# Two-layer transformer mixing Fourier, dilated, differential, state-space and gated linear attention

A Trainium2 kernel in Tile, and a series of changes to it. Each change is traced through the code, then its result is given.

Activations stay in SBUF as eight [128, 512] tiles `x`, and the layers are unrolled by Python loops into one straight-line program. Weights arrive by DMA as "wr" tiles, are split by ScalarE and VectorE into a rounded high half "wh" and a remainder "wl", and `mm3` multiplies the halves on TensorE in three passes that accumulate in a PSUM bank. Intermediates live in 32 rotating "g" slots, a few wider "sb" slots and the "sw", "s", "xh" and "xl" tags, and PSUM results use eight one-bank "b" slots. In `mix`, projections, gates, attention steps and merges are interleaved so that the engines overlap. Tile derives all semaphores from the tile accesses and hands a slot on once the earlier tile's last reader is done.

## The inputs

The reference program's inputs, by name, type and shape:

~~~text
x: float32 [1, 512, 1024]
g_ffn1: float32 [2, 1024]
w_ffn1_gate: float32 [2, 1024, 2816]
w_ffn1_up: float32 [2, 1024, 2816]
w_ffn1_down: float32 [2, 2816, 1024]
g_mix: float32 [2, 1024]
w_in: float32 [2, 1024, 3712]
w_gate: float32 [2, 1024, 3072]
b_gate: float32 [2, 3072]
w_br_a: float32 [2, 1024, 1024]
w_br_b: float32 [2, 128, 1024]
w_br_c: float32 [2, 512, 1024]
w_out: float32 [2, 1024, 1024]
lam_q1: float32 [2, 64]
lam_k1: float32 [2, 64]
lam_q2: float32 [2, 64]
lam_k2: float32 [2, 64]
subln_g: float32 [2, 128]
rel_bias: float32 [32, 10]
g_ffn2: float32 [2, 1024]
w_ffn2_gate: float32 [2, 1024, 2816]
w_ffn2_up: float32 [2, 1024, 2816]
w_ffn2_down: float32 [2, 2816, 1024]
g_final: float32 [1024]
even_norm_g_2: float32 [1, 1024]
even_w_in_2: float32 [1, 1024, 5120]
sb_q_norm_g_2: float32 [1, 128]
sb_k_norm_g_2: float32 [1, 128]
s5_lambda_re_2: float32 [1, 32, 64]
s5_lambda_im_2: float32 [1, 32, 64]
s5_log_dt_2: float32 [1, 32]
s5_b_re_2: float32 [1, 32, 64, 16]
s5_b_im_2: float32 [1, 32, 64, 16]
s5_c_re_2: float32 [1, 32, 16, 64]
s5_c_im_2: float32 [1, 32, 16, 64]
s5_d_2: float32 [1, 32, 16]
s5_w_glu_2: float32 [1, 512, 512]
s5_b_glu_2: float32 [1, 512]
even_w_out_2: float32 [1, 1536, 1024]
odd_norm_g_2: float32 [1, 1024]
odd_w_in_2: float32 [1, 1024, 3088]
gla_w_gate_2: float32 [1, 16, 512]
gla_b_gate_2: float32 [1, 512]
gla_o_norm_g_2: float32 [1, 256]
odd_w_out_2: float32 [1, 1024, 1024]
~~~

## The kernel

This version passes the check below. Parts that the changes do not touch are left out, as marked.

~~~python
import math
from contextlib import ExitStack
import numpy as np
import concourse.bass as bass
import concourse.tile as tile
from concourse import mybir
F32 = mybir.dt.float32
F32R = mybir.dt.float32r
AF = mybir.ActivationFunctionType
ALU = mybir.AluOpType
AX = mybir.AxisListType
PSUM = bass.MemoryType.PSUM
DRAM = bass.MemoryType.DRAM
P = 128
S = 512
D = 1024
KD = D // P
D_FF = 2816
DEPTH = 2
EPS = 1e-6
E32 = float(np.float32(math.e))
E_REST = 1.0 - math.log(E32)
LAM_INIT = [0.8 - 0.6 * math.exp(-0.3 * l) for l in range(DEPTH)]
NEG = -8e30
PARAMS = [
# ... lines 26 to 30 left out
NPAR = sum(n for _, n in PARAMS)
NCONST = 256
def _bf(x):
    parts, rest = [], x
    for _ in range(3):
        m, e = math.frexp(rest)
        c = math.ldexp(round(m * 256), e - 8)
        parts.append(c)
        rest -= c
    return parts + [rest]
class Kern:
    def __init__(self, ctx, tc, ins, out, dbg=None):
        self.tc, self.nc, self.ins, self.out, self.dbg = tc, tc.nc, ins, out, dbg
        self.cp = ctx.enter_context(tc.tile_pool(name="cp", bufs=1))
        self.wp = ctx.enter_context(tc.tile_pool(name="wp", bufs=2))
        self.sp = ctx.enter_context(tc.tile_pool(name="sp", bufs=2))
        self.sm = ctx.enter_context(tc.tile_pool(name="sm", bufs=8))
        self.ps = ctx.enter_context(tc.tile_pool(name="ps", bufs=8, space=PSUM))
        self.dp = ctx.enter_context(tc.tile_pool(name="dp", bufs=1, space=DRAM))
        self.n = 0
    def nm(self, s):
        self.n += 1
        return f"{s}{self.n}"
    def g(self, dt=F32):
        return self.sp.tile([P, S], dt, tag="g", name=self.nm("g"), bufs=NG)
    def spare(self, tag, n, dt=F32):
        return self.sp.tile([P, S], dt, tag=tag, name=self.nm(tag), bufs=n)
    def side(self, i, dt=F32):
        return self.spare("sw", 6, dt) if i < 6 else self.spare("s", 2, dt)
    def big(self, dt=F32):
        return self.sp.tile([P, 1280], dt, tag="sb", name=self.nm("sb"), bufs=4)
    def bank(self):
        return self.ps.tile([P, 512], F32, tag="b", name=self.nm("b"))
    def tiny(self, w):
        return self.sm.tile([P, w], F32, tag=f"y{w}", name=self.nm("y"))
    def const(self, shape, name, dt=F32):
        return self.cp.tile(shape, dt, name=name)
    def split(self, src, hi=None, lo=None):
        hi = self.g(F32R) if hi is None else hi
        lo = self.g(F32R) if lo is None else lo
        self.nc.scalar.activation(hi, src, AF.Copy)
        self.nc.vector.tensor_tensor(out=lo, in0=src, in1=hi.bitcast(F32), op=ALU.subtract)
        return hi, lo
    def weights(self, src, k0=0, nk=None):
        nc = self.nc
        src = src[:, k0:k0 + nk, :] if nk is not None else src
        _, nk, n = src.shape
        raw = self.wp.tile([P, nk, n], F32, tag="wr", name=self.nm("wr"), bufs=2)
        nc.sync.dma_start(raw, src)
        hi = self.wp.tile([P, nk, n], F32R, tag="wh", name=self.nm("wh"))
        lo = self.wp.tile([P, nk, n], F32R, tag="wl", name=self.nm("wl"))
        for j in range(0, n, P):
            js = slice(j, j + P)
            nc.scalar.activation(hi[:, :, js], raw[:, :, js], AF.Copy)
            nc.vector.tensor_tensor(out=lo[:, :, js], in0=raw[:, :, js], in1=hi.bitcast(F32)[:, :, js],
                                    op=ALU.subtract)
        return hi, lo
    def weights7(self, src):
        nc = self.nc
        raw = self.wp.tile([P, KD, 256], F32, tag="wr", name=self.nm("wr"), bufs=2)
        nc.sync.dma_start(raw, src)
        hi = self.wp.tile([P, KD, 256], F32R, tag="wh", name=self.nm("wh")).rearrange("p k n -> p (k n)")
        lo = self.wp.tile([P, KD, 256], F32R, tag="wl", name=self.nm("wl")).rearrange("p k n -> p (k n)")
        h = KD // 2
        v3 = lambda t: t.rearrange("p (k n) -> p k n", n=P)
        a = {(i, j): raw[:, j * h:(j + 1) * h, i * P:(i + 1) * P] for i in range(2) for j in range(2)}
        at = [v3(hi[:, i * S:(i + 1) * S]) for i in range(4)], [v3(lo[:, i * S:(i + 1) * S]) for i in range(4)]
        def parts(x, i=None):
            o = (at[0][i], at[1][i]) if i is not None else (v3(self.spare("sw", 6, F32R)), v3(self.spare("sw", 6, F32R)))
            return self.split(x, *o)
        both = v3(hi[:, 0:2 * S]), v3(lo[:, 0:2 * S])
        self.split(raw[:, :, 0:P], *both)
        a11, a12 = [(at[0][i], at[1][i]) for i in range(2)]
        a22 = parts(a[1, 1], 2)
        s1, s2 = v3(self.spare("s", 2)), v3(self.spare("s", 2))
        self.tt(s1, a[1, 0], a[1, 1], ALU.add)
        p1 = parts(s1, 3)
        self.tt(s2, s1, a[0, 0], ALU.subtract)
        p2 = parts(s2)
        self.tt(s1, a[0, 0], a[1, 0], ALU.subtract)
        p3 = parts(s1)
        self.tt(s2, a[0, 1], s2, ALU.subtract)
        p4 = parts(s2)
        return {1: a11, 2: a12, 3: p4, 4: a22, 5: p1, 6: p2, 7: p3}
    def tokens7(self, xs, gcols):
# ... lines 116 to 121 left out
        out = {i: [] for i in range(1, 8)}
        def step(k):
            x0, x1 = self.spare("sw", 6), self.spare("sw", 6)
            ta, tb = self.spare("s", 2), self.spare("s", 2)
            self.act(x0, self.x[k], AF.Copy, scale=gcols[:, k:k + 1])
            self.act(x1, self.x[k + h], AF.Copy, scale=gcols[:, k + h:k + h + 1])
            t1, t2, t3, t4 = ta[:, 0:H], ta[:, H:], tb[:, 0:H], tb[:, H:]
            self.tt(t1, x0[:, H:], x0[:, 0:H], ALU.subtract)
            self.tt(t2, x1[:, H:], t1, ALU.subtract)
            self.tt(t3, x1[:, H:], x0[:, H:], ALU.subtract)
            self.tt(t4, t2, x1[:, 0:H], ALU.subtract)
            for n, (i, t) in enumerate(((4, t4), (5, t1), (6, t2), (7, t3))):
                out[i].append(self.split(t, room[2 * n][k], room[2 * n + 1][k]))
            cut = lambda a, c: tuple(t[:, c * H:(c + 1) * H] for t in a)
            out[1].append(cut(xs[k], 0))
            out[2].append(cut(xs[k + h], 0))
            out[3].append(cut(xs[k + h], 1))
        return out, [lambda k=k: step(k) for k in range(h)]
    def form_a7(self, w, x):
# ... lines 141 to 143 left out
        for n, i in enumerate((1, 2, 6, 7, 5, 4, 3)):
# ... lines 145 to 147 left out
            for k in range(KD // 2):
                self.mm3(p[i], (w[i][0][:, k, :], w[i][1][:, k, :]), x[i][k], k == 0, k == KD // 2 - 1)
        self.act(c11, p[1], AF.Copy)
        self.tt(c21, c11, p[6], ALU.add)
# ... lines 152 to 157 left out
        return o
    def mm3(self, out, l, r, start, stop):
        t = self.nc.tensor
        t.matmul(out, l[0], r[0], start=start, stop=False)
        t.matmul(out, l[0], r[1], start=False, stop=False)
        t.matmul(out, l[1], r[0], start=False, stop=stop)
    def mm(self, out, l, r, start=True, stop=True):
        self.nc.tensor.matmul(out, l, r, start=start, stop=stop)
    def form_a(self, w, j, xs, b=None):
        b = self.bank() if b is None else b
        js = slice(j * P, (j + 1) * P)
        for k, x in enumerate(xs):
            self.mm3(b, (w[0][:, k, js], w[1][:, k, js]), x, k == 0, k == len(xs) - 1)
        return b
    def form_a2(self, w, xs):
        b = [self.bank(), self.bank()]
        for k, x in enumerate(xs):
            for j in range(2):
                js = slice(j * P, (j + 1) * P)
                self.mm3(b[j], (w[0][:, k, js], w[1][:, k, js]), x, k == 0, k == len(xs) - 1)
        return b
    def form_a_late(self, w, xs, late=2):
        b, n = [self.bank(), self.bank()], len(xs)
        for ks in (range(n - late), range(n - late, n)):
            for j in range(2):
                js = slice(j * P, (j + 1) * P)
                for k in ks:
                    self.mm3(b[j], (w[0][:, k, js], w[1][:, k, js]), xs[k], k == 0, k == n - 1)
        return b
    def form_b(self, out, w, t, xs, start=True):
        ts = slice(t * P, (t + 1) * P)
        for k, x in enumerate(xs):
            self.mm3(out, (x[0][:, ts], x[1][:, ts]), (w[0][:, k, :], w[1][:, k, :]), start and k == 0,
                     k == len(xs) - 1)
    def tt(self, out, a, b, op, eng=None):
        return (eng or self.nc.vector).tensor_tensor(out=out, in0=a, in1=b, op=op)
    def ts(self, out, a, s1, op0, s2=None, op1=None, eng=None):
        kw = {} if op1 is None else {"op1": op1}
        return (eng or self.nc.vector).tensor_scalar(out=out, in0=a, scalar1=s1, scalar2=s2, op0=op0, **kw)
    def stt(self, out, a, s, b, op0, op1, eng=None):
        (eng or self.nc.vector).scalar_tensor_tensor(out=out, in0=a, scalar=s, in1=b, op0=op0, op1=op1)
    def act(self, out, a, f, **kw):
        self.nc.scalar.activation(out, a, f, **kw)
    def rsqrt(self, v, n):
        r = self.tiny(n)
        self.last = self.tt(r, v, self.mhalf.to_broadcast([P, n]), ALU.pow, self.nc.gpsimd)
        return r
    def expo(self, out, x, n):
        p, q = self.sm.tile([P, n], F32, tag=f"ex{n}", name=self.nm("ex"), bufs=1), \
            self.sm.tile([P, n], F32, tag=f"ey{n}", name=self.nm("ey"), bufs=1)
        self.tt(p, self.e32.to_broadcast([P, n]), x, ALU.pow, self.nc.gpsimd)
        self.ts(q, x, E_REST, ALU.mult, 1.0, ALU.add)
        self.tt(out, p, q, ALU.mult)
    def transpose(self, out, a):
        self.nc.tensor.transpose(out, a, self.ident)
    def setup(self):
        nc, ins = self.nc, self.ins
        self.x = [self.const([P, S], f"x{k}") for k in range(KD)]
        cols = self.const([P, NPAR], "par")
        nc.sync.dma_start(cols, ins["params"])
        warm = self.const([P, 1], "warm")
        nc.vector.memset(warm, 0.0)
        self.act(warm, warm, AF.Silu)
        raw, hi, lo = (self.wp.tile([P, KD, 256], dt, tag=t, name=self.nm(t), bufs=2)
                       for t, dt in (("wr", F32), ("wh", F32R), ("wl", F32R)))
        for k in range(KD):
            if k % 2 == 0:
                ks = slice(k, k + 2)
                nc.sync.dma_start(raw[:, ks, :], ins["w_ffn1_gate"][0][0][:, ks, :])
                self.split(raw[:, ks, :], hi[:, ks, :], lo[:, ks, :])
            nc.sync.dma_start(self.x[k], ins["x"][k])
        self.first = hi, lo
        self.par, at = {}, 0
        for name, n in PARAMS:
            self.par[name] = cols[:, at:at + n]
            at += n
        cc = self.const([P, NCONST], "cc")
# ... lines 235 to 243 left out
        nc.vector.memset(self.nones, -1.0)
        self.ts(self.ntri, self.tri, -1.0, ALU.mult)
        self.bglu = self.const([P, 4], "bglu")
        self.ts(self.bglu, self.par["s5_b_glu_2"], 0.5, ALU.mult)
        self.bh = self.const([P, 48], "bh")
        self.ts(self.bh, self.par["b_gate"], 0.5, ALU.mult)
    def norm_start(self, gcols):
        xs = []
        for k in range(KD):
            hi = self.sp.tile([P, S], F32R, tag="xh", name=self.nm("xh"), bufs=KD)
            lo = self.sp.tile([P, S], F32R, tag="xl", name=self.nm("xl"), bufs=KD)
            gc = gcols[:, k:k + 1]
            self.act(hi, self.x[k], AF.Copy, scale=gc)
            self.stt(lo, self.x[k], gc, hi.bitcast(F32), ALU.mult, ALU.subtract)
            xs.append((hi, lo))
        return xs
    def squares(self, gcols=None):
        acc = None
        for k in range(KD):
# ... lines 263 to 265 left out
            else:
                self.act(q, self.x[k], AF.Square, scale=gcols[:, k:k + 1])
            if acc is not None:
                self.tt(q, q, acc, ALU.add)
            acc = q
        return acc
    def col_sums(self, acc):
        b = self.bank()
        for t in range(4):
            self.mm(b[:, t:t + 1], acc[:, t * P:(t + 1) * P], self.ones[:, 0:1])
        return b[:, 0:4]
    def rms(self, ss, n, width, eps):
        ms = self.tiny(n)
        self.ts(ms, ss, 1.0 / width, ALU.mult, eps, ALU.add)
        return self.rsqrt(ms, n)
    def diag(self, rcol):
        dg = self.g()
        for t in range(4):
            self.ts(dg[:, t * P:(t + 1) * P], self.ident, rcol[:, t:t + 1], ALU.mult)
        return dg
# ... lines 286 to 292 left out
    def ffn(self, gcols, wg, wu, wd, ups, extra=(), start=False):
# ... lines 294 to 296 left out
        R = None
# ... lines 298 to 363 left out
    def biases(self):
        self.tb = self.dp.tile([10, 1024], F32, name="tb")
# ... lines 366 to 372 left out
    def short_biases(self):
        nc = self.nc
        self.bias12 = self.g().rearrange("p (h g k) -> p h g k", h=2, g=2)
        for gi in range(2):
            for h in range(2):
                w = self.toeplitz(2 + 2 * gi + h, 0, 4, 509)
                nc.gpsimd.tensor_copy(self.bias12[:, h, gi, :], w[:, ::4])
    def toeplitz(self, row, at, step, n):
        w = self.g()
        first = 511 - at - (n - 1)
        base = self.tb[row:row + 1, first:first + 1]
        self.nc.scalar.dma_start(w[:, 0:n], bass.AP(tensor=base.tensor, offset=base.offset, ap=[[step, P], [1, n]]))
        return w[:, 0:n][:, ::-1]
# ... lines 386 to 412 left out
    def softmax_logits(self, b, bias, n, m):
        e = self.g()
        self.nc.vector.tensor_tensor_reduce(out=e[:, 0:n], in0=b, in1=bias, op0=ALU.add, op1=ALU.max, scale=0.125,
                                            scalar=-3e38, accum_out=m)
        return e
    def form_b_pair(self, w, t, xs, rcol, out):
        b = self.bank()
        for i in range(2):
            self.form_b(b[:, i * 256:(i + 1) * 256], w, t + i, xs)
        for i in range(2):
            self.act(out(i), b[:, i * 256:(i + 1) * 256], AF.Copy, scale=rcol[:, t + i:t + i + 1])
# ... lines 424 to 432 left out
    def stacked(self, q, k):
        out = []
        for h in range(2):
            r, o = slice(h * 64, (h + 1) * 64), slice((1 - h) * 64, (2 - h) * 64)
            z, hi, lo = self.g(F32R), self.g(F32R), self.g(F32R)
            self.act(hi[r, :], k[r, :], AF.Copy)
            self.tt(lo[r, :], k[r, :], hi.bitcast(F32)[r, :], ALU.subtract)
            self.nc.sync.dma_start(hi.bitcast(F32)[o, :], hi.bitcast(F32)[r, :])
            self.nc.sync.dma_start(lo.bitcast(F32)[o, :], lo.bitcast(F32)[r, :])
            self.act(z[r, :], q[r, :], AF.Copy)
            self.tt(z[o, :], q[r, :], z.bitcast(F32)[r, :], ALU.subtract)
            out.append((z, hi, lo))
        return out
    def stacked_product(self, b, qk, qs):
        z, hi, lo = qk
        self.mm(b, z[:, qs], hi, True, False)
        self.mm(b, z[:, qs], lo, False, True)
    def diff_steps(self, l, qk, v, yc):
        nc = self.nc
        st = {}
        def scores(h, qb):
            qs = slice(qb * P, (qb + 1) * P)
            bias = self.toeplitz(6 + h, -P * qb, 1, S)
            m, s, rs, nm, f = self.tiny(2), self.tiny(2), self.tiny(2), self.tiny(2), self.tiny(1)
            e = []
            for i in range(2):
                b = self.bank()
                self.stacked_product(b, qk[h][i], qs)
                e.append(self.softmax_logits(b, bias, S, m[:, i:i + 1]))
            self.ts(nm, m, -1.0, ALU.mult)
            for i in range(2):
                self.act(e[i], e[i], AF.Exp, bias=nm[:, i:i + 1], accum_out=s[:, i:i + 1])
            nc.vector.reciprocal(rs, s)
            self.stt(f, s[:, 0:1], self.nlam[:, l:l + 1], rs[:, 1:2], ALU.mult, ALU.mult)
            if qb == 0:
                st[h] = (self.tiny(4), self.tiny(4), self.bank())
            nc.vector.tensor_copy(st[h][0][:, qb:qb + 1], rs[:, 0:1])
            self.stt(e[0], e[1], f, e[0], ALU.mult, ALU.add)
            st[h, qb] = e[0]
        def turn(h, qb):
            b = self.bank()
            for kt in range(4):
                self.transpose(b[:, kt * P:(kt + 1) * P], st[h, qb][:, kt * P:(kt + 1) * P])
            aT = self.g()
            self.act(aT, b, AF.Copy)
            st[h, qb] = aT
        def values(h, qb):
            r0, ss, bo = st[h]
            qs = slice(qb * P, (qb + 1) * P)
            for kt in range(4):
                self.mm(bo[:, qs], st[h, qb][:, kt * P:(kt + 1) * P], v[kt][:, h * P:(h + 1) * P], kt == 0, kt == 3)
            jk = self.g()
            self.act(jk[:, 0:P], bo[:, qs], AF.Square, scale=r0[:, qb:qb + 1], accum_out=ss[:, qb:qb + 1])
            if qb == 3:
                rr = self.rms(ss, 4, P, 1e-5)
                f4 = self.tiny(4)
                self.tt(f4, rr, r0, ALU.mult)
                y = self.g()
                for q in range(4):
                    q_ = slice(q * P, (q + 1) * P)
                    self.act(y[:, q_], bo[:, q_], AF.Copy, scale=f4[:, q:q + 1])
                st[h] = y
        def finish(h):
            y = st[h]
            b = self.bank()
            for qb in range(4):
                qs = slice(qb * P, (qb + 1) * P)
                self.transpose(b[:, qs], y[:, qs])
            hi, lo = self.g(F32R), self.g(F32R)
            self.act(hi, b, AF.Copy, scale=self.sg[:, l:l + 1])
            self.stt(lo, b, self.sg[:, l:l + 1], hi.bitcast(F32), ALU.mult, ALU.subtract)
            yc.append((hi, lo))
        return scores, turn, values, finish
# ... lines 506 to 529 left out
    def dil_steps(self, l, q, k, v, yb):
# ... lines 531 to 534 left out
        def scores(bl, h):
# ... lines 536 to 540 left out
            for gi in (1, 2):
                self.mm(b1[:, (gi - 1) * P:gi * P], q[gi][h][:, qs], k[gi][:, qs])
            e0 = self.softmax_logits(b0, bias, S, m[:, 0:1])
            e1 = self.softmax_logits(b1[:, 0:256], self.bias12[:, h].rearrange("p g k -> p (g k)"), 256, m[:, 1:2])
            self.ts(nm, m[:, 0:1], m[:, 1:2], ALU.max, -1.0, ALU.mult)
            self.act(e0, e0, AF.Exp, bias=nm, accum_out=s[:, 0:1])
            self.act(e1[:, 0:256], e1[:, 0:256], AF.Exp, bias=nm, accum_out=s[:, 1:2])
            self.tt(t, s[:, 0:1], s[:, 1:2], ALU.add)
            nc.vector.reciprocal(rs, t)
# ... lines 550 to 561 left out
        def values(bl, h):
            p0, p1, rs = st[bl, h]
            if h == 0:
                st[bl] = self.g()
            bo = self.bank()
            o = h * 64
            for kt in range(4):
                self.mm(bo[:, 0:64], p0[:, kt * P:(kt + 1) * P], v[0][:, kt * P + o:kt * P + o + 64], kt == 0, False)
            for gi in range(2):
                self.mm(bo[:, 0:64], p1[:, gi * P:(gi + 1) * P], v[1 + gi][:, bl * P + o:bl * P + o + 64], False,
                        gi == 1)
            self.act(st[bl][:, o:o + 64], bo[:, 0:64], AF.Copy, scale=rs)
        def finish():
            yT = self.bank()
            for bl in range(4):
                self.transpose(yT[:, bl * P:(bl + 1) * P], st[bl][:, 0:P])
            hi, lo = self.g(F32R), self.g(F32R)
            self.act(perm(hi), blocked(yT), AF.Copy)
            self.tt(perm(lo), blocked(yT), perm(hi.bitcast(F32)), ALU.subtract)
            yb.append((hi, lo))
        return scores, turn, values, finish
    def fourier_steps(self, l, xs, rcol, ya):
        st = {}
        def project(c):
            w = self.weights(self.ins["w_in_a"][l][c])
            a = [self.g(), self.g()]
            for t in range(0, 4, 2):
                self.form_b_pair(w, t, xs, rcol, lambda i: a[t // 2][:, i * 256:(i + 1) * 256])
            parts = []
            for op in (ALU.add, ALU.subtract):
                s = self.g()
                self.tt(s, a[0], a[1], op)
                parts.append(self.split(s))
            st[c] = parts
        def sequence(c):
            sh, sl = self.ft_seq
            parts, out = st[c], []
            for gi in range(2):
                pe, po = self.bank(), self.bank()
                for par, b in ((0, pe), (1, po)):
                    for k in range(2):
                        cs = slice(k * 256 + gi * P, k * 256 + gi * P + P)
                        at = slice(par * 256, par * 256 + 256)
                        self.mm3(b[:, 0:256], (parts[par][0][:, cs], parts[par][1][:, cs]),
                                 (sh[k][:, at], sl[k][:, at]), k == 0, k == 1)
                hi, lo = self.g(F32R), self.g(F32R)
                for b, at, ds in ((pe, 0, slice(0, 129)), (po, 0, slice(129, 385)), (pe, 129, slice(385, 512))):
                    src = b[:, at:at + ds.stop - ds.start]
                    self.split(src, hi[:, ds], lo[:, ds])
                out.append((hi, lo))
            st[c] = out
        def channels(c):
            ch, cl = self.ft_ch
            for hi, lo in st[c]:
                bu, bv = self.bank(), self.bank()
                for b, at, n, cs in ((bu, 0, 258, slice(0, P)), (bv, 256, 256, slice(P, 2 * P))):
                    self.mm3(b[:, 0:n], (ch[:, cs], cl[:, cs]), (hi[:, at:at + n], lo[:, at:at + n]), True, True)
                u, y = self.g(), self.g()
                self.act(u[:, 0:257], bu[:, 0:257], AF.Copy)
                self.act(y[:, 0:257:256], bu[:, 0:129:128], AF.Copy)
                ve, vo = bv[:, 129:256], bv[:, 1:129]
                self.tt(y[:, 2:256:2], u[:, 1:128], ve, ALU.subtract)
                self.tt(y[:, 1:256:2], u[:, 129:257], vo, ALU.subtract)
                self.tt(y[:, 510:256:-2], u[:, 1:128], ve, ALU.add)
                self.tt(y[:, 511:256:-2], u[:, 129:257], vo, ALU.add)
                ya.append(self.split(y))
        return project, sequence, channels
    def mix(self, l):
        nc, ins = self.nc, self.ins
        w_in = ins["w_in"][l]
        self.short_biases()
        xs = self.norm_start(self.par["g_mix"][:, l * KD:(l + 1) * KD])
        cT, qk, v, yc = [], {}, [], []
        dq, dk, dv, yb, ya = [], [], [], [], []
        held, th = {}, {}
        def chunk(key, src):
            if key not in held:
                held.clear()
                held[key] = self.weights(src)
            return held[key]
        def dil(n):
            w = chunk(("d", n // 2), w_in[6 + n // 2] if n < 8 else ins["w_in_vb"][l])
            return self.form_a(w, n % 2, xs)
        def diff(n):
            b = self.form_a(chunk(("c", n // 2), w_in[n // 2]), n % 2, xs)
            t = self.g()
            self.tt(t, b, R, ALU.mult)
            cT.append(t)
        def gate(i, n):
            w = chunk(("g", i, n // 2), ins["w_gate"][l][i * 4 + n // 2])
            b = self.form_a(w, n % 2, xs)
            t = self.side(n) if i == 1 else self.g()
            self.tt(t, b, R, ALU.mult)
            at = l * 24 + i * 8 + n
            self.act(t, t, AF.Tanh, scale=0.5, bias=self.bh[:, at:at + 1])
            th[i, n] = t
        merged = [None] * KD
        ws = {}
        def branch(i, c, w_br):
            if (i, c) not in ws and c < KD // 2:
                ws[i, c] = self.weights(w_br[l][c])
        def branch_b():
            for c in range(2):
                raw = self.g()
                nc.sync.dma_start(raw, ins["w_br_b"][l][c][:, 0, :])
                hi, lo = self.split(raw)
                for i in range(2):
                    ws[1, 2 * c + i] = [t[:, i * 256:(i + 1) * 256].rearrange("p (k n) -> p k n", k=1) for t in (hi, lo)]
        def merge(i, n, ys, w_br=None):
            if w_br is not None:
                branch(i, n // 2, w_br)
                if n % 2 == 1:
# ... lines 674 to 688 left out
        R = self.rows(rcol)
# ... lines 690 to 692 left out
        self.dil_values(dv)
        scores, turn, values, fin = self.dil_steps(l, dq, dk, dv, yb)
        todo = [(bl, h) for bl in range(4) for h in range(2)]
        for i in range(9):
            if i < 8:
                scores(*todo[i])
            if i > 0:
                turn(*todo[i - 1])
            if i < 7:
                diff(i + 1)
            elif i == 7:
                v = [t[:, at:at + S] for t in (self.big(), self.big()) for at in (0, S)]
                w = chunk(("v", 0), w_in[4])
                self.form_b_pair(w, 0, xs, rcol, lambda i: v[i][:, 0:256])
            else:
                self.form_b_pair(w, 2, xs, rcol, lambda i: v[2 + i][:, 0:256])
            if i > 0:
                values(*todo[i - 1])
            if i == 6:
                qk[0] = self.stacked(cT[4], cT[0])
        w = chunk(("v", 1), w_in[5])
        self.form_b_pair(w, 0, xs, rcol, lambda i: v[i][:, 256:512])
        fin()
        branch_b()
        self.form_b_pair(w, 2, xs, rcol, lambda i: v[2 + i][:, 256:512])
        scores, turn, values, finish = self.diff_steps(l, qk, v, yc)
        todo = [(h, qb) for h in range(4) for qb in range(4)]
        project, sequence, channels = self.fourier_steps(l, xs, rcol, ya)
        for i in range(18):
            if i < 16:
                scores(*todo[i])
            if i > 1:
                turn(*todo[i - 2])
            if i < 8:
                gate(1, i)
            elif i < 16:
                gate(2, i - 8)
            else:
                project(i - 16)
            if 0 < i < 9:
                merge(1, i - 1, yb)
            if i > 1:
                values(*todo[i - 2])
                if i > 2 and todo[i - 3][1] == 3:
                    finish(todo[i - 3][0])
            if i == 15:
                self.dft()
            if i % 4 == 0 and i < 12:
                qk[i // 4 + 1] = self.stacked(cT[4 + i // 4 + 1], cT[i // 4 + 1])
        sequence(0)
        gate(0, 0)
        finish(3)
        branch(2, 0, ins["w_br_c"])
        gate(0, 1)
        for n in range(KD):
            merge(2, n, yc, ins["w_br_c"])
        channels(0)
        project(2)
        sequence(1)
        gate(0, 2)
        channels(1)
        project(3)
        sequence(2)
        gate(0, 3)
        channels(2)
        gate(0, 4)
        sequence(3)
        gate(0, 5)
        channels(3)
        for n in range(KD):
            if n + 6 < KD:
                gate(0, n + 6)
            merge(0, n, ya, ins["w_br_a"])
        ms = [self.split(m) for m in merged]
        for c in range(KD // 2):
            w = self.weights(ins["w_out"][l][c])
            for j in range(2):
                b = self.form_a(w, j, ms)
                n = 2 * c + j
                self.stt(self.x[n], b, 0.5, self.x[n], ALU.mult, ALU.add)
    def s5_setup(self):
        nc, ins = self.nc, self.ins
        re, im, ldt = (self.par[f"s5_{n}_2"] for n in ("lambda_re", "lambda_im", "log_dt"))
        keep, work, used = self.g(), self.g(), [0, 0]
        def A(n, w=16):
            i = 1 if n in ("s5th", "s5kk", "s5t2") else 0 if n in ("s5cn", "s5sn") else 2
            if i == 2:
                return self.tiny(w)
            used[i] += w
            return (keep, work)[i][:, used[i] - w:used[i]]
        dt, ar, ai, r = A("s5dt"), A("s5ar"), A("s5ai"), A("s5r")
        self.expo(dt, ldt, 16)
        self.tt(ar, re, dt, ALU.mult)
        self.tt(ai, im, dt, ALU.mult)
        self.expo(r, ar, 16)
        self.s5_r = self.const([P, 16], "s5_r")
        nc.vector.tensor_copy(self.s5_r, r)
        W = 9 * 16
        th, kk = A("s5th", W), A("s5kk", W)
        for j in range(9):
            self.ts(th[:, j * 16:(j + 1) * 16], ai, float(2 ** j), ALU.mult)
        self.ts(kk, th, 1.0 / (2.0 * math.pi), ALU.mult, 12582912.0, ALU.add)
        self.ts(kk, kk, -12582912.0, ALU.add)
        for c in _bf(2.0 * math.pi):
            self.stt(th, kk, -c, th, ALU.mult, ALU.add)
        self.ts(th, th, 0.5, ALU.mult)
        t2, s, c = A("s5t2", W), A("s5s", W), A("s5c", W)
        self.tt(t2, th, th, ALU.mult)
# ... lines 801 to 865 left out
        self.s5_store = [[self.dp.tile([P, S], F32, name=f"s5_{n}{q}") for n in ("vr", "vi", "cs")]
                         for q in range(4)]
        self.s5_cst, self.s5_kst = ([self.dp.tile([P, 1024], F32, name=f"s5_{n}{q}") for q in range(4)]
                                    for n in ("cst", "kst"))
        self.s5_pad = [self.dp.tile([P, 256], F32, name=f"s5_pad{q}") for q in range(4)]
        self.s5_us, self.s5_ys = ([self.dp.tile([P, S], F32, name=f"s5_{n}{q}") for q in range(4)]
                                  for n in ("us", "ys"))
    def s5_keep(self):
        self.s5_kept = self.dp.tile([3, P, S], F32, name="s5_kept")
        for i, t in enumerate((self.s5_cs, self.s5_both, self.s5_pow)):
            n = S if i == 1 else 288
            self.nc.gpsimd.dma_start(self.s5_kept[i][:, 0:n], t[:, 0:n])
# ... lines 878 to 893 left out
        def powers(first):
            return [st["a"][:, i * 36 + first * 4:i * 36 + (first + 8) * 4].rearrange("p (e j) -> p j e", j=4)
                    .rearrange("p j (e c) -> p j e c", c=1).to_broadcast([P, 4, 8, 16]) for i in range(2)]
        def product(x, y, op):
            o, t = self.g(), self.g()
            self.tt(v4(o), x[0], y[0], ALU.mult)
            self.tt(v4(t), x[1], y[1], ALU.mult)
            self.tt(o, o, t, op)
            return o
# ... lines 903 to 932 left out
        def inputs(i):
            if i == 0:
                st["x"] = []
            bb = [over(b) for b in st["b"]]
            st["x"].append(product(powers(1), bb, ALU.subtract) if i == 0 else product(powers(1), bb[::-1], ALU.add))
# ... lines 938 to 944 left out
        def shifted():
            for e in range(8):
                src = self.s5_pad[q][:, 16 + 16 * e:144 + 16 * e].rearrange("(g c) m -> c g m", g=8)
                gp.dma_start(self.s5_kst[q][e * 16:(e + 1) * 16, :].rearrange("c (g m) -> c g m", g=8), src)
        def both(*fs):
            return lambda: [f() for f in fs]
# ... lines 951 to 955 left out
        def start():
            a = st["a"] = self.g()
            for i in range(2):
                gp.dma_start(a[:, i * 48:(i + 1) * 48].rearrange("p (k j) -> p k j", j=8),
                             self.s5_kept[0][:, i * 144 + 48:i * 144 + 144].rearrange("p (k j) -> p k j", j=16)
                             [:, :, 8 * q2:8 * q2 + 8])
# ... lines 962 to 979 left out
        def store():
            for h in range(2):
                for i in range(2):
                    gp.dma_start(self.s5_store[2 * q2 + h][2][:, i * 256:(i + 1) * 256],
                                 st["t"][i][:, h * 256:(h + 1) * 256])
# ... lines 985 to 1003 left out
        def feed(q):
            up = self.g()
            self.act(up.rearrange("p (k b) -> p k b", k=8), us[q].rearrange("p (b k) -> p k b", k=8), AF.Copy)
            nc.sync.dma_start(self.s5_us[q], up)
# ... lines 1008 to 1079 left out
        def strict(t, at, fill):
            nc.gpsimd.affine_select(out=t[:, at:at + P], in_=t[:, at:at + P], pattern=[[1, P]], base=0,
                                    channel_multiplier=-1, compare_op=ALU.is_gt, fill=fill)
# ... lines 1083 to 1120 left out
        def values(h):
            z, v = st[h], heads[h][2]
            bo = self.bank()
            for i, (m, at) in enumerate(where):
                n = S - i * P
                self.mm(bo[:, i * P:], v[i], z[:, m * S + at:m * S + at + n], i == 0, i == 3)
            o = self.side(h)
            self.nc.vector.tensor_copy(o, bo)
            st[h] = o
        def gated(h, sz):
            o = st.pop(h)
            self.tt(o, o, sz, ALU.mult)
            oa.append(o)
        return logits, sums, values, gated
    def qk_half(self, w, t, xs, rcol, st):
# ... lines 1136 to 1148 left out
        for i in range(4):
            for h in range(2):
                v = a[i // 2][:, (i % 2) * 256 + h * P:(i % 2) * 256 + (h + 1) * P]
                self.ts(v, v, r[:, 2 * i + h:2 * i + h + 1], ALU.mult)
    def qk_turn(self, st, gcol, scale):
        a, out = st["a"], []
        for h in range(2):
# ... lines 1156 to 1162 left out
    def even(self):
# ... lines 1164 to 1193 left out
        def silu_unit(w, j):
            b = self.form_a(w, j, xs)
            s = self.g()
            self.tt(s, b, R, ALU.mult)
            self.act(s, s, AF.Silu)
            return s
# ... lines 1200 to 1266 left out
        ob = []
        os_ = [self.split(o) for o in oa[:4]]
        for c in range(2):
            w = self.weights(ins["s5_w_glu"][c])
            for j in range(2):
                n = 2 * c + j
                b = self.form_a(w, j, yp)
                th = self.g()
                self.act(th, b, AF.Tanh, scale=0.5, bias=self.bglu[:, n:n + 1])
                self.stt(th, th, 1.0, ys[n], ALU.add, ALU.mult)
                self.stt(th, th, 0.5, ob_s[n], ALU.mult, ALU.mult)
                ob.append(self.split(th, *(self.sp.tile([P, S], F32R, tag=t, name=self.nm(t), bufs=KD) for t in ("xh", "xl"))))
        os_ += [self.split(o) for o in oa[4:]] + [None] + ob
        banks, ws = [], {}
        def part(n, ks, first, last):
            if n % 2 == 0 and first:
                ws[n // 2] = [self.weights(ins["even_w_out"][n // 2], k, 6) for k in (6, 0)][::-1]
            if first:
                banks.append(self.bank())
            js = slice((n % 2) * P, (n % 2 + 1) * P)
            for k in ks:
                w = ws[n // 2][k // 6]
                self.mm3(banks[n], (w[0][:, k % 6, js], w[1][:, k % 6, js]), os_[k], first and k == ks[0],
                         last and k == ks[-1])
        sums(7)
        ks = [8, 9, 10, 11, 0, 1, 2, 3, 4, 5, 6]
        part(0, ks, True, False)
        values(7)
        gated(7, sz.pop(7))
        os_[7] = self.split(oa[7])
        part(1, ks, True, False)
        for n in range(KD):
            part(n, [7] if n < 2 else ks + [7], n >= 2, True)
            self.tt(self.x[n], banks[n], self.x[n], ALU.add)
    def odd(self):
        nc, ins = self.nc, self.ins
        gp = nc.gpsimd
        xs = self.norm_start(self.par["odd_norm_g_2"])
        w_in = ins["odd_w_in"]
        raw = self.wp.tile([P, KD, P], F32, tag="wr", name=self.nm("wr"), bufs=2)
        gp.memset(raw, 0.0)
        nc.sync.dma_start(raw[:, :, 0:16], ins["odd_w_r"])
        w = (self.wp.tile([P, KD, P], F32R, tag="wh", name=self.nm("wh")),
             self.wp.tile([P, KD, P], F32R, tag="wl", name=self.nm("wl")))
        self.split(raw, *w)
        wgt = self.g()
        gp.memset(wgt, 0.0)
        nc.scalar.dma_start(wgt[0:16, :], ins["gla_w_gate"])
        step = self.g()
        gp.memset(step, 1.0)
        gp.memset(step[:, 0:512:64], 0.0)
        acc = self.squares()
        br = self.form_a(w, 0, xs)
        w = self.weights(w_in[0])
        bq = [self.form_a(w, 0, xs)]
        rcol = self.const([P, 4], "rco")
        nc.vector.tensor_copy(rcol, self.rms(self.col_sums(acc), 4, D, EPS))
        bq.append(self.form_a(w, 1, xs))
        R = self.rows(rcol)
# ... lines 1326 to 1328 left out
        def scaled(b, i=None):
            t = self.g() if i is None else self.side(i)
            self.tt(t, b, R, ALU.mult)
            return t
        def decay(h):
            b = self.bank()
            self.mm(b, wgt[:, h * P:(h + 1) * P], r)
            a, e = self.g(), self.g()
            self.ts(a, b, self.par["gla_b_gate_2"][:, h:h + 1], ALU.add)
            self.act(e, a, AF.Abs)
            self.act(e, e, AF.Exp, scale=-1.0)
            cum.append((a, e))
        def decay_sum(h):
            a, e = cum[h]
            self.act(e, e, AF.Ln, bias=1.0)
            self.stt(a, a, 0.0, e, ALU.min, ALU.subtract)
            self.ts(a, a, 1.0 / 16.0, ALU.mult)
            nc.vector.tensor_tensor_scan(out=a, data0=step, data1=a, initial=0.0, op0=ALU.mult, op1=ALU.add)
            cum[h] = a
        def queries(h):
# ... lines 1349 to 1486 left out
    def dump(self):
        for k in range(KD):
            self.nc.sync.dma_start(self.out[k], self.x[k])
NG = 32
UP7 = [(3, 4, 6, 7, 9, 10)] * 4
def nothing():
    pass
def build(tc, ins, out, upto=99, first=0):
    with ExitStack() as ctx:
        K = Kern(ctx, tc, ins, out)
# ... lines 1497 to 1522 left out
        K.dump()
def _chunks(w, cols=256):
    *b, k, n = w.shape
    r = len(b)
    w = w.reshape(*b, k // P, P, n // cols, cols)
    return np.ascontiguousarray(w.transpose(*range(r), r + 2, r + 1, r, r + 3))
def _cols(v):
    return v.reshape(-1, P).T
def _consts():
# ... lines 1532 to 1549 left out
    ev, od = np.arange(129) * 2, np.arange(128) * 2 + 1
    seq = np.concatenate([np.cos(ang(ev, 512)), np.sin(ang(ev[1:128], 512)), np.cos(ang(od, 512)),
                          np.sin(ang(od, 512))], 1)
    seq = seq.astype(np.float32).reshape(2, P, S).transpose(1, 0, 2)
    c = np.arange(P)
    a = 2.0 * np.pi * ((c[:, None] * c[None, :]) % P) / P
    chan = (np.concatenate([np.cos(a), np.sin(a)], 1) / 256.0).astype(np.float32)
    return {"c_mats": mats, "c_bucket": oh, "c_group": group, "c_dft": np.ascontiguousarray(seq), "c_chan": chan}
def layout(inputs):
# ... lines 1559 to 1561 left out
    for name, n in PARAMS:
        v = f[name]
        if name in ("s5_lambda_re_2", "s5_lambda_im_2"):
            v = v[0].reshape(16, P)
        elif name == "s5_log_dt_2":
            v = np.repeat(v[0], 64).reshape(16, P)
        p.append(_cols(v))
    d["params"] = np.ascontiguousarray(np.concatenate(p, axis=1))
    for name in ("w_ffn1_gate", "w_ffn1_up", "w_ffn1_down", "w_ffn2_gate", "w_ffn2_up", "w_ffn2_down", "w_gate",
                 "w_br_a", "w_br_c", "w_out"):
        d[name] = _chunks(f[name])
    d["w_br_b"] = _chunks(f["w_br_b"], 512)
    w = f["w_in"]
    d["w_in_a"] = _chunks(w[:, :, 0:1024])
    order = np.concatenate([w[:, :, 2688:3200], w[:, :, 2176:2688], w[:, :, 3200:3712], w[:, :, 1024:2048]], axis=2)
    d["w_in"] = _chunks(order)
    d["w_in_vb"] = _chunks(w[:, :, 2048:2176], P)[:, 0]
    d["rel_bias"] = f["rel_bias"]
    lam = np.stack([f["lam_q1"], f["lam_k1"], f["lam_q2"], f["lam_k2"]], axis=1)
    d["lam_v"] = lam.reshape(1, 512)
    d["even_w_in"] = _chunks(f["even_w_in_2"][0])
    d["even_w_out"] = _chunks(f["even_w_out_2"][0])
    d["s5_w_glu"] = _chunks(f["s5_w_glu_2"][0])
    w = f["odd_w_in_2"][0]
    d["odd_w_in"] = _chunks(w[:, 0:3072])
    d["odd_w_r"] = _chunks(w[:, 3072:3088], 16)[0]
    d["odd_w_out"] = _chunks(f["odd_w_out_2"][0])
    d["gla_w_gate"] = f["gla_w_gate_2"][0]
    for n in ("s5_b_re", "s5_b_im"):
# ... lines 1591 to 1597 left out
def kernel(**inputs):
    import concourse.bacc as bacc
    from concourse.bass_utils import run_bass_kernel_spmd
    nc = bacc.Bacc("TRN2", target_bir_lowering=False, num_devices=1)
    arrays = layout(inputs)
    ins = {k: nc.dram_tensor(f"in_{k}", v.shape, mybir.dt.from_np(v.dtype), kind="ExternalInput").ap()
           for k, v in arrays.items()}
    out = nc.dram_tensor("out_y", (KD, P, S), F32, kind="ExternalOutput").ap()
    with tile.TileContext(nc) as tc:
        build(tc, ins, out)
    r = run_bass_kernel_spmd(nc, [{f"in_{k}": v for k, v in arrays.items()}], core_ids=[0])
# ... lines 1609 to 1611 left out
~~~

## The check

Each version is built for the chip and then run in the instruction-level simulator with its race detector on. The run must end, and the outputs must be finite and agree with the reference within bounds. A version can fail by a data race (a PSUM bank conflict among them), a semaphore race, a deadlock, NaN or inf, wrong values, a read of memory that it has not written, or a refusal by the build. The simulator fills memory that was never written with NaN and refuses most reads of bytes that still belong to an earlier tile. Tile gives a tile its slot at its first write; tiles of one tag take their slots in the order in which the code first writes them, while other ready work may be reordered; a deadlock over slots is found when the kernel is built.

## Change 1, to the kernel above

~~~diff
--- before.py
+++ after.py
@@ -44,6 +44,8 @@
         self.cp = ctx.enter_context(tc.tile_pool(name="cp", bufs=1))
         self.wp = ctx.enter_context(tc.tile_pool(name="wp", bufs=2))
         self.sp = ctx.enter_context(tc.tile_pool(name="sp", bufs=2))
+        self.pp = ctx.enter_context(tc.tile_pool(name="pp", bufs=1))
+        self.lp = ctx.enter_context(tc.tile_pool(name="lp", bufs=2))
         self.sm = ctx.enter_context(tc.tile_pool(name="sm", bufs=8))
         self.ps = ctx.enter_context(tc.tile_pool(name="ps", bufs=8, space=PSUM))
         self.dp = ctx.enter_context(tc.tile_pool(name="dp", bufs=1, space=DRAM))
@@ -71,6 +73,9 @@
         self.nc.scalar.activation(hi, src, AF.Copy)
         self.nc.vector.tensor_tensor(out=lo, in0=src, in1=hi.bitcast(F32), op=ALU.subtract)
         return hi, lo
+    def low(self, nk, n):
+        t = self.lp.tile([P, KD * 256], F32R, tag="wl", name=self.nm("wl"))
+        return t[:, 0:nk * n].rearrange("p (k n) -> p k n", n=n)
     def weights(self, src, k0=0, nk=None):
         nc = self.nc
         src = src[:, k0:k0 + nk, :] if nk is not None else src
@@ -78,7 +83,7 @@
         raw = self.wp.tile([P, nk, n], F32, tag="wr", name=self.nm("wr"), bufs=2)
         nc.sync.dma_start(raw, src)
         hi = self.wp.tile([P, nk, n], F32R, tag="wh", name=self.nm("wh"))
-        lo = self.wp.tile([P, nk, n], F32R, tag="wl", name=self.nm("wl"))
+        lo = self.low(nk, n)
         for j in range(0, n, P):
             js = slice(j, j + P)
             nc.scalar.activation(hi[:, :, js], raw[:, :, js], AF.Copy)
@@ -90,7 +95,7 @@
         raw = self.wp.tile([P, KD, 256], F32, tag="wr", name=self.nm("wr"), bufs=2)
         nc.sync.dma_start(raw, src)
         hi = self.wp.tile([P, KD, 256], F32R, tag="wh", name=self.nm("wh")).rearrange("p k n -> p (k n)")
-        lo = self.wp.tile([P, KD, 256], F32R, tag="wl", name=self.nm("wl")).rearrange("p k n -> p (k n)")
+        lo = self.low(KD, 256).rearrange("p k n -> p (k n)")
         h = KD // 2
         v3 = lambda t: t.rearrange("p (k n) -> p k n", n=P)
         a = {(i, j): raw[:, j * h:(j + 1) * h, i * P:(i + 1) * P] for i in range(2) for j in range(2)}
@@ -218,8 +223,8 @@
         warm = self.const([P, 1], "warm")
         nc.vector.memset(warm, 0.0)
         self.act(warm, warm, AF.Silu)
-        raw, hi, lo = (self.wp.tile([P, KD, 256], dt, tag=t, name=self.nm(t), bufs=2)
-                       for t, dt in (("wr", F32), ("wh", F32R), ("wl", F32R)))
+        raw, hi = (self.wp.tile([P, KD, 256], dt, tag=t, name=self.nm(t), bufs=2) for t, dt in (("wr", F32), ("wh", F32R)))
+        lo = self.low(KD, 256)
         for k in range(KD):
             if k % 2 == 0:
                 ks = slice(k, k + 2)
@@ -1307,7 +1312,7 @@
         gp.memset(raw, 0.0)
         nc.sync.dma_start(raw[:, :, 0:16], ins["odd_w_r"])
         w = (self.wp.tile([P, KD, P], F32R, tag="wh", name=self.nm("wh")),
-             self.wp.tile([P, KD, P], F32R, tag="wl", name=self.nm("wl")))
+             self.low(KD, P))
         self.split(raw, *w)
         wgt = self.g()
         gp.memset(wgt, 0.0)
~~~

The change moves the low halves of the split weights from the "wl" tag of wp to fixed-width tiles in a new pool lp, sliced by low, and adds an unused pool pp. Two things are to be checked: whether every nk * n passed to low fits in KD * 256 columns, and whether the pools together fit in SBUF with "wl" keeping two slots for every caller.

`low` slices `t[:, 0:nk * n]` out of `KD * 256` = 2048 columns, 8 KiB per partition. `weights7` and `setup` pass 8 × 256, `odd` passes 8 × 128, and `weights` passes its source's shape, such as 6 × 256 for `even_w_out`. Nine rows of 256 are impossible for any caller: `weights` gives "wr", "wh" and "wl" equal shapes, so six slots would take 54 KiB. Beside them stand 132 KiB of "g", "sw", "s", "sb", "xh" and "xl", 16 KiB of `x`, 1 KiB of `cc`, 5 KiB of "y144" and "y16", and `bh`. That exceeds the 208 KiB which the Trainium skill's page "SBUF — State Buffer" calls usable, yet the kernel before the diff builds. Every slice fits.

In wp, "wl" was two slots of 8 KiB under `bufs=2`. All four printed requests for it now go to lp, one tag of 8 KiB with `bufs=2`: 16 KiB leave wp and 16 KiB enter lp. `pp` is given no tile, so it needs no bytes. Two slots still rotate among the same callers in the same order.

Verdict: it passes the check.

Result: the version passed the check.

## Change 2, to the kernel above

~~~diff
--- before.py
+++ after.py
@@ -710,11 +710,8 @@
                 values(*todo[i - 1])
             if i == 6:
                 qk[0] = self.stacked(cT[4], cT[0])
-        w = chunk(("v", 1), w_in[5])
-        self.form_b_pair(w, 0, xs, rcol, lambda i: v[i][:, 256:512])
         fin()
         branch_b()
-        self.form_b_pair(w, 2, xs, rcol, lambda i: v[2 + i][:, 256:512])
         scores, turn, values, finish = self.diff_steps(l, qk, v, yc)
         todo = [(h, qb) for h in range(4) for qb in range(4)]
         project, sequence, channels = self.fourier_steps(l, xs, rcol, ya)
~~~

The change removes the load of w_in[5] and both form_b_pair calls that write columns 256:512 of the v tiles. Two things are to be checked: whether every column of v[kt] that values in diff_steps reads is written beforehand, and whether no later code depends on the weights held under ("v", 1).

At `i == 7`, `mix` builds `v` as four 512-column views of two new `big` tiles. The calls that remain write through `v[i][:, 0:256]` and `v[2 + i][:, 0:256]`, so each view gets its lower 256 columns. `v` then goes only to `diff_steps`, where `values` reads `v[kt][:, h * P:(h + 1) * P]` for `h` from 0 to 3. Heads 0 and 1 read columns 0:256; heads 2 and 3 read 256:512, whose writers were the two deleted calls.

`held` keeps one key at a time. The next `chunk` call is in `gate(1, 0)` with key `("g", 1, 0)`, which loads its own weights, so the missing `("v", 1)` disturbs nothing.

The loop reaches `todo[8]`, which is (2, 0), in `values` at `i == 10`. Its `kt == 0` matmul reads `v[0][:, 256:384]`. The "sb" tile took its slot when columns 0:256 were written, but it never wrote these 128, so the bytes still belong to the slot's earlier tile and the read is refused. On a chip, heads 2 and 3 would be multiplied by stale data.

Verdict: it reads memory that it has not written, or goes out of bounds.

Result: the version read memory that it had not written, or went out of bounds.

~~~text
RuntimeError: Attempt to read data for sbuf tensor sb751_4632 (id: 618) accessed memory that's potentially conflicting with
  - sb45_309 (line 61, 
~~~

## Change 3, to the kernel above

This one passes the check and is taken as given; later changes start from it.

~~~diff
--- before.py
+++ after.py
@@ -189,6 +189,24 @@
         for k, x in enumerate(xs):
             self.mm3(out, (x[0][:, ts], x[1][:, ts]), (w[0][:, k, :], w[1][:, k, :]), start and k == 0,
                      k == len(xs) - 1)
+    def broad(self, src, xs, rcol, out):
+        h = KD // 2
+        w = []
+        def step(second):
+            if not w:
+                w.extend([self.weights(src, 0, h), self.weights(src, h, h)])
+            ts = [2, 3] if second else [0, 1]
+            b = {t: self.bank() for t in ts}
+            order = [(t, i) for i in range(2) for t in ts] if second else [(t, i) for t in ts for i in range(2)]
+            for t, i in order:
+                cs = slice(t * P, (t + 1) * P)
+                for k in range(h):
+                    x = xs[i * h + k]
+                    self.mm3(b[t], (x[0][:, cs], x[1][:, cs]), (w[i][0][:, k, :], w[i][1][:, k, :]), i + k == 0,
+                             i == 1 and k == h - 1)
+                if i == 1:
+                    self.act(out(t), b[t], AF.Copy, scale=rcol[:, t:t + 1])
+        return lambda: step(False), lambda: step(True)
     def tt(self, out, a, b, op, eng=None):
         return (eng or self.nc.vector).tensor_tensor(out=out, in0=a, in1=b, op=op)
     def ts(self, out, a, s1, op0, s2=None, op1=None, eng=None):
~~~

## Change 4, on top of change 3

~~~diff
--- before.py
+++ after.py
@@ -601,16 +601,20 @@
     def fourier_steps(self, l, xs, rcol, ya):
         st = {}
         def project(c):
-            w = self.weights(self.ins["w_in_a"][l][c])
-            a = [self.g(), self.g()]
-            for t in range(0, 4, 2):
-                self.form_b_pair(w, t, xs, rcol, lambda i: a[t // 2][:, i * 256:(i + 1) * 256])
-            parts = []
+            if c % 2 == 0:
+                a = st["a"] = [self.g() for _ in range(4)]
+                st["steps"] = self.broad(self.ins["w_in_a"][l][c // 2], xs, rcol, lambda t: a[t])
+                st["steps"][0]()
+                return
+            st["steps"][1]()
+            a, parts = st["a"], []
             for op in (ALU.add, ALU.subtract):
-                s = self.g()
-                self.tt(s, a[0], a[1], op)
-                parts.append(self.split(s))
-            st[c] = parts
+                parts.append([])
+                for t in range(2):
+                    s = self.g()
+                    self.tt(s, a[t], a[t + 2], op)
+                    parts[-1].append(self.split(s))
+            st[c - 1] = st[c] = parts
         def sequence(c):
             sh, sl = self.ft_seq
             parts, out = st[c], []
@@ -618,9 +622,9 @@
                 pe, po = self.bank(), self.bank()
                 for par, b in ((0, pe), (1, po)):
                     for k in range(2):
-                        cs = slice(k * 256 + gi * P, k * 256 + gi * P + P)
+                        cs = slice((c % 2) * 256 + gi * P, (c % 2) * 256 + gi * P + P)
                         at = slice(par * 256, par * 256 + 256)
-                        self.mm3(b[:, 0:256], (parts[par][0][:, cs], parts[par][1][:, cs]),
+                        self.mm3(b[:, 0:256], (parts[par][k][0][:, cs], parts[par][k][1][:, cs]),
                                  (sh[k][:, at], sl[k][:, at]), k == 0, k == 1)
                 hi, lo = self.g(F32R), self.g(F32R)
                 for b, at, ds in ((pe, 0, slice(0, 129)), (po, 0, slice(129, 385)), (pe, 129, slice(385, 512))):
@@ -658,7 +662,7 @@
                 held[key] = self.weights(src)
             return held[key]
         def dil(n):
-            w = chunk(("d", n // 2), w_in[6 + n // 2] if n < 8 else ins["w_in_vb"][l])
+            w = chunk(("d", n // 2), w_in[4 + n // 2] if n < 8 else ins["w_in_vb"][l])
             return self.form_a(w, n % 2, xs)
         def diff(n):
             b = self.form_a(chunk(("c", n // 2), w_in[n // 2]), n % 2, xs)
@@ -720,19 +724,16 @@
                 diff(i + 1)
             elif i == 7:
                 v = [t[:, at:at + S] for t in (self.big(), self.big()) for at in (0, S)]
-                w = chunk(("v", 0), w_in[4])
-                self.form_b_pair(w, 0, xs, rcol, lambda i: v[i][:, 0:256])
+                v_steps = self.broad(ins["w_in_v"][l], xs, rcol, lambda t: v[t])
+                v_steps[0]()
             else:
-                self.form_b_pair(w, 2, xs, rcol, lambda i: v[2 + i][:, 0:256])
+                v_steps[1]()
             if i > 0:
                 values(*todo[i - 1])
             if i == 6:
                 qk[0] = self.stacked(cT[4], cT[0])
-        w = chunk(("v", 1), w_in[5])
-        self.form_b_pair(w, 0, xs, rcol, lambda i: v[i][:, 256:512])
         fin()
         branch_b()
-        self.form_b_pair(w, 2, xs, rcol, lambda i: v[2 + i][:, 256:512])
         scores, turn, values, finish = self.diff_steps(l, qk, v, yc)
         todo = [(h, qb) for h in range(4) for qb in range(4)]
         project, sequence, channels = self.fourier_steps(l, xs, rcol, ya)
@@ -767,9 +768,9 @@
         channels(0)
         project(2)
         sequence(1)
+        project(3)
+        channels(1)
         gate(0, 2)
-        channels(1)
-        project(3)
         sequence(2)
         gate(0, 3)
         channels(2)
@@ -1590,8 +1591,9 @@
         d[name] = _chunks(f[name])
     d["w_br_b"] = _chunks(f["w_br_b"], 512)
     w = f["w_in"]
-    d["w_in_a"] = _chunks(w[:, :, 0:1024])
-    order = np.concatenate([w[:, :, 2688:3200], w[:, :, 2176:2688], w[:, :, 3200:3712], w[:, :, 1024:2048]], axis=2)
+    d["w_in_a"] = _chunks(w[:, :, 0:1024], 512)
+    d["w_in_v"] = _chunks(w[:, :, 3200:3712], 512)[:, 0]
+    order = np.concatenate([w[:, :, 2688:3200], w[:, :, 2176:2688], w[:, :, 1024:2048]], axis=2)
     d["w_in"] = _chunks(order)
     d["w_in_vb"] = _chunks(w[:, :, 2048:2176], P)[:, 0]
     d["rel_bias"] = f["rel_bias"]
~~~

The change computes v and the Fourier projections with broad on 512-column weights, and regroups parts, the w_in layout and the calls to match. Two things are to be checked: whether no other weights call needs a wh or wl slot between the two steps of each broad, and whether the new chunk indices and parts[par][k] slices select the same data as before.

The first step of a `broad` loads two halves of 4 × 512 = 2048 columns, taking both "wh" and both "wl" slots until the second step's matmuls. `v_steps[0]()` runs at `i == 7` and `v_steps[1]()` at `i == 8`, while `diff` is last called at `i == 6`. `project(0)` and `project(1)` run at `i` 16 and 17, after the last `gate(2, i - 8)` at 15. Between `project(2)` and `project(3)` stands only `sequence(1)`, which takes banks and "g" tiles; `gate(0, 2)` comes afterwards. No third weight tile is requested inside a pair. The longer-lived "g" tiles fit as well: at `gate(0, 1)`, eight `th[2, n]`, eight halves in `yc`, eight in `parts`, four in `out`, two gates, one for `R` and one for `self.ft_ch` make 32 of 32 slots.

Without 3200:3712, `order` keeps chunks 0 to 3 for `diff` and moves 1024:2048 from 6..9 to 4..7, where `w_in[4 + n // 2]` reads. `w_in_v` holds old chunks 4 and 5 side by side, and `out(t)` fills all of `v[t]`. `w_in_a[l][c // 2]` pairs two old chunks, hence the offset `(c % 2) * 256`. Old columns from `k * 256` combined token blocks k and k + 2; `parts[par][k]` combines `a[k]` and `a[k + 2]`. `sequence` rebinds `st[c]` without altering the shared list.

Verdict: it passes the check.

Result: the version passed the check.
